# A change to a kernel

A Trainium2 kernel in raw Bass. Each change is traced through the code before it is run; then its result is given, and at the end why.

## The inputs

From the reference program:

~~~python
D_MODEL = 2048
BATCH = 1
SEQ = 256
DEPTH = 1
GLA_HEADS = 4
GLA_DK = 256
GLA_DV = 512
GLA_GATE_RANK = 16
GLA_GATE_TEMP = 16.0
GLA_CHUNK = 64
DSA_HEADS = 16
DSA_HEAD_DIM = 128
IDX_HEADS = 16
IDX_DIM = 64
DSA_TOPK = 256
DSA_QBLOCK = 128
MEM_LEN = 256
XATTN_HEADS = 4
XATTN_HEAD_DIM = D_MODEL // XATTN_HEADS
PEER_HEADS = 8
PEER_NKEYS = 128
PEER_NEXPERTS = PEER_NKEYS * PEER_NKEYS
PEER_KEY_DIM = 256
PEER_HALF = PEER_KEY_DIM // 2
PEER_TOPK = 16
PEER_BLOCK = 64
ROPE_THETA = 10000.0
RMS_EPS = 1e-6
IN_WIDTHS = (
    GLA_HEADS * GLA_DK,
    GLA_HEADS * GLA_DK,
    GLA_HEADS * GLA_DV,
    GLA_HEADS * GLA_DV,
    GLA_GATE_RANK,
    DSA_HEADS * DSA_HEAD_DIM,
    DSA_HEAD_DIM,
    DSA_HEAD_DIM,
    IDX_HEADS * IDX_DIM,
    IDX_DIM,
    IDX_HEADS,
    D_MODEL,
    D_MODEL,
)
IN_DIM = sum(IN_WIDTHS)
kernel_name = "hybrid_gla_dsa_peer_block"
_drawn_inputs = setup_inputs
def setup_inputs(seed: int = 0) -> dict:
    key = jax.random.key(seed)
    ks = jax.random.split(key, 24)
    f32 = jnp.float32
    D = D_MODEL
    L = DEPTH
    def nrm(k, shape, scale):
        return jax.random.normal(k, shape, f32) * scale
    def gain(k, shape):
        return 1.0 + 0.02 * jax.random.normal(k, shape, f32)
    return {
        "x": nrm(ks[0], (BATCH, SEQ, D), 1.0),
        "mem": nrm(ks[1], (BATCH, MEM_LEN, D), 1.0),
        "positions": jnp.broadcast_to(jnp.arange(SEQ, dtype=jnp.int32), (BATCH, SEQ)),
        "norm_mix_g": gain(ks[2], (L, D)),
        "w_in": nrm(ks[3], (L, D, IN_DIM), D ** -0.5),
        "gla_gate_w2": nrm(ks[4], (L, GLA_GATE_RANK, GLA_HEADS * GLA_DK), GLA_GATE_RANK ** -0.5),
        "gla_gate_b": nrm(ks[5], (L, GLA_HEADS * GLA_DK), 0.1),
        "gla_head_norm_g": gain(ks[6], (L, GLA_HEADS, GLA_DV)),
        "w_proj_gla": nrm(ks[7], (L, GLA_HEADS * GLA_DV, D), (GLA_HEADS * GLA_DV) ** -0.5),
        "w_proj_dsa": nrm(ks[8], (L, DSA_HEADS * DSA_HEAD_DIM, D), (DSA_HEADS * DSA_HEAD_DIM) ** -0.5),
        "w_out": nrm(ks[9], (L, D, D), D ** -0.5),
        "norm_x_g": gain(ks[10], (L, D)),
        "norm_mem_g": gain(ks[11], (L, D)),
        "w_xq": nrm(ks[12], (L, D, XATTN_HEADS * XATTN_HEAD_DIM), D ** -0.5),
        "w_xk": nrm(ks[13], (L, D, XATTN_HEADS * XATTN_HEAD_DIM), D ** -0.5),
        "w_xv": nrm(ks[14], (L, D, XATTN_HEADS * XATTN_HEAD_DIM), D ** -0.5),
        "w_xo": nrm(ks[15], (L, XATTN_HEADS * XATTN_HEAD_DIM, D), (XATTN_HEADS * XATTN_HEAD_DIM) ** -0.5),
        "norm_ffn_g": gain(ks[16], (L, D)),
        "peer_wq": nrm(ks[17], (L, D, PEER_HEADS * PEER_KEY_DIM), D ** -0.5),
        "peer_sub_keys": nrm(ks[18], (L, PEER_HEADS, 2, PEER_NKEYS, PEER_HALF), PEER_HALF ** -0.5),
        "peer_u": nrm(ks[19], (L, PEER_NEXPERTS, D), D ** -0.5),
        "peer_v": nrm(ks[20], (L, PEER_NEXPERTS, D), 0.5),
        "norm_final_g": gain(ks[21], (D,)),
    }
def setup_inputs(seed=0):
    import zlib
    import numpy as np
    out = dict(_drawn_inputs(seed))
    spreads = {}
    factors = {'gla_head_norm_g': 2.787,
     'norm_x_g': 4.819,
     'norm_mem_g': 3.886,
     'norm_final_g': 7.622,
     'norm_ffn_g': 5.867}
    for name, (base, spread) in spreads.items():
        noise = np.random.default_rng([zlib.crc32(name.encode()), seed]).standard_normal(out[name].shape)
        drawn = base * np.exp(spread * noise) if base else spread * noise
        out[name] = jnp.asarray(drawn.astype(out[name].dtype))
    for name, factor in factors.items():
        out[name] = (out[name] * factor).astype(out[name].dtype)
    return out
~~~

## The kernel

This version passes the check below. Parts that the changes do not touch are left out, as marked.

~~~python
from contextlib import ExitStack, contextmanager
import numpy as np
import concourse.bass as bass
from concourse import mybir
F32 = mybir.dt.float32
F32R = mybir.dt.float32r
I32 = mybir.dt.int32
U32 = mybir.dt.uint32
ALU = mybir.AluOpType
ACT = mybir.ActivationFunctionType
AX = mybir.AxisListType
P = 128
T = 256
TT = T // P
D = 2048
KT = D // P
CH = 256
UQ = 4
UK = KT // UQ
EPS = 1e-6
GLA_H, DK, DV, RANK = 4, 256, 512, 16
GATE_TEMP = 16.0
DSA_H, DH, IDX_H, IDX_D = 16, 128, 16, 64
TOPK = min(256, T // 4)
XH, XD = 4, D // 4
PEER_H, NKEYS, PTOP = 8, 128, 16
GROUPS = TT * PEER_H
# ... lines 28 to 34 stand in the diff
LATE_ROWS = 2 * PTOP * len(LATE)
LATE_STEP = 24
UNIT = 4
UNITS = T // UNIT
# ... lines 39 to 44 stand in the diff
                  ("d_q", DSA_H * DH), ("d_k", DH), ("d_v", DH), ("i_q", IDX_H * IDX_D), ("i_k", IDX_D), ("i_w", IDX_H),
                  ("gate_a", D), ("gate_b", D)):
    COL[_name] = _at
    _at += _w
IN_DIM = _at
IQ = 0
DQ = IQ + 2
GB = DQ + 4
GL = GB + 8
GA = GL + 12
XK = GA + 8
WO = XK + 4
XV = WO + 4
XQ = XV + 4
XO = XQ + 4
PQ = XO + 4
END = PQ + 4
LEVELS = (64, 32, 16, 8, 4, 2, 1)
C_IDENT = 0
C_MASK = P
C_COLS = C_MASK + P * len(LEVELS)
C_IOTA = C_COLS + 8
C_END = C_IOTA + NKEYS
INV_D, SGN_D, INV_I, SGN_I, EPSC = range(C_COLS, C_COLS + 5)
G_MIX, G_X, G_MEM, G_FFN, G_HEAD, G_BIAS, G_ROWS = 0, 16, 32, 48, 64, 80, 88
TWO_PI_1 = 6.28125
TWO_PI_2 = 0.00193500518798828125
# ... lines 72 to 77 left out
def constants():
# ... lines 79 to 89 left out
    c[:, C_IOTA:] = np.arange(NKEYS, dtype=np.float32)
    return c
class Chain:
    def __init__(self, eng, sem, apart):
        self.eng, self.sem, self.apart, self.base, self.n = eng, sem, apart, 0, 0
# ... lines 95 to 100 left out
    def loop(self, lo, hi, per):
        start = self.base + self.n
        with self.eng.Fori(lo, hi) as i:
# ... lines 104 to 107 left out
class Apart:
    def __init__(self, eng, met):
        self.eng, self.met, self.value = eng, met, eng.alloc_register("wait_value")
    def __call__(self, sem, value):
        if isinstance(value, int):
            wait(self.eng, sem, value)
# ... lines 114 to 117 left out
def wait(eng, sem, value):
    if not isinstance(value, int) or value > 0:
        eng.wait_ge(sem, value)
def hybrid_block(nc, a):
    ctx = ExitStack()
    sems = {}
    def sem(name):
        if name not in sems:
            sems[name] = ctx.enter_context(nc.semaphore(name))
        return sems[name]
    base = (nc.sbuf_base + 63) // 64 * 64
    K = 1024
    def sb(name, shape, at, dt=F32):
        return nc.alloc_sbuf_tensor_at("b_" + name, [P] + list(shape), dt, offset=base + int(at))[:]
    RAW, HI, LO, ACTV, ATTN, HT, SCR, MRG, WRK, SML = (0, 32 * K, 48 * K, 64 * K, 96 * K, 128 * K, 144 * K, 160 * K,
# ... lines 133 to 141 left out
    scr = sb("scr", [KT, T], SCR)
# ... lines 143 to 146 left out
    memN = sb("memN", [TT, D], SCR)
    memT = sb("memT", [KT, T], WRK)
    SMALLW = 3 * P + IDX_H + RANK
    ROWS = DH + IDX_H + RANK
# ... lines 151 to 165 left out
    qbuf = sb("qbuf", [2, 2, T], SCR)
    swap = sb("swap", [2, T], SCR + 4 * K)
    rot = sb("rot", [2, T], SCR + 6 * K)
    probs = sb("probs", [4, 3, P], SCR + 8 * K)
    cum = sb("cum", [2 * GLA_H, T], WRK)
    attn = sb("attn", [3, P], WRK + 8 * K)
    decay = [sb(f"decay{n}", [2, T], WRK + (9.5 + 2 * n) * K) for n in range(2)]
    osq = sb("osq", [4, T], WRK + 9.5 * K)
    gz = sb("gz", [8, T], SCR)
    ge = sb("ge", [8, T], SCR + 8 * K)
    qg = sb("qg", [2, T], SCR)
    kg = sb("kg", [2, T], SCR + 2 * K)
    onorm = sb("onorm", [4, T], SCR)
    vg = sb("vg", [TT, DV], SCR + 4 * K)
    swish = sb("swish", [4, T], SCR + 8 * K)
    zlev = [sb("zlev0", [2, T], SCR + 12 * K), sb("zlev1", [2, T], SCR + 14 * K), sb("zlev2", [2, T], WRK + 13.5 * K)]
    qx = sb("qx", [2, 4, T], SCR)
    px = sb("px", [2, TT, T], SCR + 8 * K)
    pxT = sb("pxT", [2, TT, T], SCR + 12 * K)
    hN = sb("hN", [TT, D], WRK)
    xnN = sb("xnN", [TT, D], HT)
    skN = sb("skN", [2 * PEER_H, P], MRG)
    skT = sb("skT", [2 * PEER_H, P], MRG + 8 * K)
    qp = sb("qp", [2, 2, T], MRG)
    sims = sb("sims", [GROUPS, 2, NKEYS], SCR)
    R = MRG + 4 * K
    sc2 = sb("sc2", [2, NKEYS], R + K)
    cand = sb("cand", [PTOP, PTOP], R + 2 * K)
    cand2 = sb("cand2", [PTOP, PTOP], R + 3 * K)
    u_ring = sb("u_ring", [RING, D], ACTV)
    u_first = sb("u_first", [RING // 2, D], RAW)
    spread = sb("spread", [TT, NKEYS, P], RAW)
# ... lines 198 to 203 stand in the diff
    e_lo = sb("e_lo", [2, BATCH, T], MRG + 8 * K, F32R)
    v_raw = [sb(f"v_raw{n}", [VCOLS], (HT if n < 2 else WRK + 4 * K) + n % 2 * 4 * K + n // 2 * 4 * K) for n in range(4)]
    v_hi = sb("v_hi", [2, VCOLS], SCR, F32R)
    v_lo = [sb(f"v_lo{n}", [VCOLS], at, F32R) for n, at in enumerate((SCR + 8 * K, SCR + 12 * K, WRK, WRK + 4 * K))]
    gfin = sb("gfin", [D], HT)
    consts = sb("consts", [C_END], SML)
    s1 = SML + 4 * ((C_END + 7) // 8 * 8)
    ones = sb("ones", [T], s1)
    gains = sb("gains", [G_ROWS], s1 + K)
    g_low = sb("g_low", [T], s1 + K + 384)
    rstd = sb("rstd", [T], s1 + 2 * K + 384)
    masked = sb("masked", [TT, P], s1 + 3 * K + 384)
    sg = sb("sg", [2, 2, T], s1 + 4 * K + 384)
    low_rows = sb("low_rows", [TT, RANK], s1 + 5 * K + 384)
    gain_rows = sb("gain_rows", [P], s1 + 4 * K + 384)
    w2 = sb("w2", [GLA_H * DK], WRK + 11.5 * K)
    isel_all = sb("isel_all", [2, GROUPS * PTOP], s1 + 4 * K + 384)
    w_all = sb("w_all", [GROUPS * PTOP], s1 + 6 * K + 384)
    turned = sb("turned", [3, T], SML + 4 * C_MASK)
    onehot = sb("onehot", [PTOP, PTOP], s1)
    idx_all = sb("idx_all", [GROUPS * PTOP], s1 + K + 384, U32)
    gates_all = sb("gates_all", [GROUPS * PTOP], s1 + 2 * K + 384)
    s0 = s1 + 3 * K + 384
    tv = sb("tv", [2, PTOP], s0)
    ti = sb("ti", [2, PTOP], s0 + 128, U32)
    tif = sb("tif", [2, PTOP], s0 + 256)
# ... lines 230 to 248 left out
    bank = [nc.alloc_psum_tensor(f"bank{n}", [P, 512], F32)[:] for n in range(8)]
# ... lines 250 to 265 left out
    def split_high(act, p, c):
        for q in range(UQ):
            act.wait_ge(w_landed[UQ * c + q], p * 16 + 16)
            wait(act, units_used, unit(p, c, q) - UQ + 1)
# ... lines 270 to 274 left out
    def multiply(pe, p, c, hi, lo, tokens_out=False, operand=None):
        wait(pe, bank_free[c], p)
        for q in range(UQ):
# ... lines 278 to 280 left out
            for n in range(2):
                for k in range(UK):
                    kt = UK * q + k
                    for t, (x, w) in enumerate(((hi, w_hi), (lo, w_hi), (hi, w_lo))):
# ... lines 285 to 288 left out
                        mm = pe.matmul(proj[c][:, n], lhs, rhs, start=(q == 0 and n == 0 and k == 0 and t == 0),
                                       stop=(q == UQ - 1 and k == UK - 1 and t == 2), skip_group_check=True)
            mm.then_inc(units_used, 1)
# ... lines 292 to 307 left out
    def squares(eng, tag, src, quarters, on_activation=True):
        for q in quarters:
            k = slice(4 * q, 4 * q + 4)
# ... lines 311 to 326 left out
    def norm_scale(dve, link, tag, src, row, quarters=range(4)):
        for q in quarters:
# ... lines 329 to 331 left out
            for k in range(4 * q, 4 * q + 4):
                ins = dve.scalar_tensor_tensor(out=scr[:, k], in0=src[:, k], scalar=gains[:, row + k:row + k + 1], in1=rstd,
# ... lines 334 to 345 left out
    def operand_low(eng, tag, src, hi, lo, pool=False, quarters=range(4)):
        for q in quarters:
            if (q in LOW_BY_POOL[tag]) == pool:
                eng.wait_ge(sem("operand_high"), nth(OPERANDS, tag, 4) + q + 1)
                s = slice(4 * q, 4 * q + 4)
                eng.tensor_tensor(lo[:, s], src[:, s], hi[:, s].bitcast(F32), ALU.subtract
                                  ).then_inc(sem("operand_low_pool" if pool else "operand_low"), 1)
    def operand_ready(eng, tag, quarters=4):
        for pool in (False, True):
            n = sum((q in LOW_BY_POOL[tag]) == pool for q in range(quarters))
            if n:
                eng.wait_ge(sem("operand_low_pool" if pool else "operand_low"), lows_before(tag, pool) + n)
    TURNED = ("x", "mem")
    def turn_in(pe, tag, src, steps=range(8)):
        before = nth(TURNED, tag, 8)
        for j in steps:
            wait(pe, sem("copied_in"), before + j - 3 if j > 3 else 0)
            for k in range(2):
                for t in range(TT):
                    mm = pe.transpose(bank[2 + j % 4][:, k * T + t * P:k * T + (t + 1) * P],
                                      src[:, t, (2 * j + k) * P:(2 * j + k + 1) * P], ident)
            mm.then_inc(sem("turned_in"), 1)
    def copy_in(act, tag, dst, steps=range(8)):
        before = nth(TURNED, tag, 8)
        for j in steps:
            act.wait_ge(sem("turned_in"), before + j + 1)
            act.activation(dst[:, 2 * j:2 * j + 2], bank[2 + j % 4].rearrange("p (k t) -> p k t", k=2),
                           ACT.Copy).then_inc(sem("copied_in"), 1)
    def row_tile(k, first=False):
        return u_first[:, k - RING // 2] if first and RING // 2 <= k < RING else u_ring[:, k % RING]
    def col_at(u):
        first = UNITS // 2
# ... lines 378 to 383 stand in the diff
        if maker == "pool":
            return pool
        return [u for u in range(UNITS) if u not in pool]
    def weights_of(b, x):
        return x[:, b % 2].rearrange("p i (a t) -> p i a t", a=TT), spread[:, :, b * BATCH:(b + 1) * BATCH].rearrange(
            "p a i t -> p i a t")
    def late_at(n):
        span = STEPS - 2 * PER_BATCH - LATE_STEP - 4
        return [m for m in range(LATE_ROWS) if LATE_STEP + span * m // LATE_ROWS == n]
    def over(eng, lo, hi, body):
        if hi - lo == 1:
            body(lo)
        else:
            with eng.Fori(lo, hi) as i:
                body(i)
    FIRST_DQ, LAST_DQ = 2 * DQ, 2 * GB - 1
    def chunk_in(s, lo, hi):
        return not isinstance(s, int) or lo <= s <= hi
    u_landed = [sem(f"u_landed{s}") for s in range(RING)]
    v_landed = [sem(f"v_landed{s}") for s in range(4)]
    w_in = a["w_in"][0]
    def square(name):
        return a[name][0]
    block = ctx.enter_context(nc.Block())
    @block.sync
    def _(sp):
        apart = Apart(sp, w_split)
        for half in range(2):
            d = slice(half * D // 2, (half + 1) * D // 2)
# ... lines 413 to 420 left out
        def stream(first, lo, hi, w, col=0):
            with sp.Fori(lo, hi) as i:
                load_pair(sp, apart, first + i, [(w, i * 2 * CH + col + c * CH) for c in range(2)])
        def gated(first, gate, w):
            with sp.Fori(0, 4) as i:
# ... lines 426 to 429 left out
        with sp.Fori(0, GLA_H) as h:
# ... lines 431 to 436 left out
        sp.wait_ge(sem("dotted"), PEER_H * PTOP)
# ... lines 438 to 446 left out
        with sp.Fori(1, NKEYS // (2 * BATCH)) as b:
            load_values(b)
        sp.wait_ge(sem("v_split"), 2 * NKEYS - 2)
# ... lines 450 to 457 left out
    def _(pool):
# ... lines 459 to 469 left out
        pool.wait_ge(sem("gla_operand"), GLA_H)
        pool.dma_start(memN, a["mem"][0].rearrange("(t p) d -> p t d", p=P)).then_inc(sem("mem_landed"), 16)
        operand_low(pool, "mem", scr, act_hi, act_lo, pool=True)
        operand_low(pool, "merged", merged, att_hi, att_lo, pool=True)
        operand_low(pool, "h2", scr, att_hi, att_lo, pool=True)
        pool.wait_ge(sem("cross_scored"), XH)
        pool.dma_start(skN, a["peer_sub_keys"][0].rearrange("h s n d -> n (h s) d")).then_inc(sem("keys_landed"), 16)
        operand_low(pool, "h3", scr, att_hi, att_lo, pool=True)
        normed(pool, "h3")
        pool.wait_ge(sem("h_rows"), 8)
        for t in range(TT):
            pool.dma_start(xnN[:, t], a["norm_ffn_g"][0].partition_broadcast(P)).then_inc(sem("ffn_gain_landed"), 16)
        u_rows = a["peer_u"][0]
        def gather_rows(g):
            pool.wait_ge(sem("routed"), g + 1)
            for k in range(PTOP):
                at = g * PTOP + k
                if at == 0:
                    pool.wait_ge(units_used, unit(PQ, 0))
                if at == RING // 2:
                    pool.wait_ge(w_split, unit(END, 0))
                if at == RING + RING // 2:
                    pool.wait_ge(units_used, unit(END, 0))
                if at >= RING:
                    pool.wait_ge(sem("dotted"), at - RING + 1)
                pool.indirect_dma_start(row_tile(k, g == 0), None, u_rows,
# ... lines 496 to 502 stand in the diff
                    at = UNIT * u + k
                    ins = pool.tensor_scalar(col_at(u)[:, k], consts[:, C_IOTA:], turned[:, 1, at:at + 1], None, ALU.is_equal)
                ins.then_inc(sem("cols_by_pool"), 1)
        gather_rows(0)
        pool.wait_ge(sem("sims_ready"), PEER_H)
        for g in range(1, EARLY):
            gather_rows(g)
        pool.wait_ge(sem("routed"), GROUPS)
        pool_cols()
        pool.wait_ge(sem("e_split"), 4)
        for m in range(LATE_ROWS):
            g, kind, k = LATE[m // (2 * PTOP)], m // PTOP % 2, m % PTOP
            if m >= 2:
                pool.wait_ge(sem("late_used"), m - 1)
            pool.indirect_dma_start(late_row[m % 2], None, (u_rows, a["peer_v"][0])[kind],
                                    bass.IndirectOffsetOnAxis(ap=idx_all[:, g * PTOP + k:g * PTOP + k + 1], axis=0)
                                    ).then_inc(sem(f"late_landed{m % 2}"), 16)
    @block.scalar
    def _(act):
        act.dma_start(consts, a["consts"]).then_inc(sem("consts_landed"), 16)
        for dst, src in ((gain_rows[G_MIX:G_X], a["norm_mix_g"][0].rearrange("(k p) -> k p", p=P)),
                         (gain_rows[G_X:G_MEM], a["norm_x_g"][0].rearrange("(k p) -> k p", p=P)),
                         (gain_rows[G_MEM:G_FFN], a["norm_mem_g"][0].rearrange("(k p) -> k p", p=P)),
                         (gain_rows[G_FFN:G_HEAD], a["norm_ffn_g"][0].rearrange("(k p) -> k p", p=P)),
                         (gain_rows[G_HEAD:G_BIAS], a["gla_head_norm_g"][0].rearrange("h (k p) -> (h k) p", p=P)),
                         (gain_rows[G_BIAS:G_ROWS], a["gla_gate_b"][0].rearrange("(k p) -> k p", p=P)),
# ... lines 529 to 555 left out
        def index_relu(s):
            for h in range(4 * s, 4 * s + 4):
                act.wait_ge(sem("idx_scored"), h + 1)
                wait(act, sem("idx_added"), h - 1)
# ... lines 560 to 587 left out
        def swap_queries(p, c):
            s = p * 2 + c
            multiplied(act, p, c)
            wait(act, sem("small_roped"), 2)
            wait(act, sem("roped"), s)
# ... lines 593 to 603 left out
        with act.Fori(4, GB) as p:
# ... lines 605 to 620 left out
        act.activation(ge, ge, ACT.Exp, scale=-1.0).then_inc(sem("gate_exp"), 1)
        act.wait_ge(sem("gate_exp"), 1)
        act.activation(ge, ge, ACT.Ln, bias=1.0).then_inc(sem("gate_ln"), 1)
        with act.Fori(1, 4) as i:
            gate_step(GB)(i)
        act.wait_ge(sem("gates_summed"), 1)
        def gla_head(h):
# ... lines 628 to 634 left out
            def evac_qk(p, c):
                multiplied(act, p, c)
                if c == 0:
                    wait(act, sem("gla_operand"), h)
# ... lines 639 to 665 left out
        with act.Fori(1, GLA_H) as h:
# ... lines 667 to 726 left out
        for h in range(XH):
            def evac(p, c, h=h):
                multiplied(act, p, c)
                wait(act, sem("cross_scored"), h - 1)
# ... lines 731 to 763 left out
        def peer_pair(p, i, last=False):
            def evac(p, c):
                multiplied(act, p, c)
                wait(act, sem("peer_scored"), i * 2 - 2 + c + 1)
                act.activation(qp[:, c], proj[c], ACT.Copy).then_inc(bank_free[c], 1)
            if i > 0:
                split_high(act, p, 1)
            evac(p, 0)
            if not last:
                split_high(act, p + 1, 0)
            evac(p, 1)
            for c in range(2):
                act.wait_ge(sem("peer_scored"), i * 2 + c + 1)
                view = bank[2 + c].rearrange("p (s t n) -> p s t n", s=2, t=TT)
                for t in range(TT):
                    dst = sims[:, bass.ds(i * 2 + (t * PEER_H + c), 1)].rearrange("p g s n -> p (g s) n")
                    ins = act.activation(dst, view[:, :, t], ACT.Copy)
                ins.then_inc(sem("sims_ready"), 1)
        act.wait_ge(sem("keys_ready"), 4)
        def gate_exp(g):
            act.wait_ge(sem("cands_ready"), g + 1)
            act.activation(egate, cv, ACT.Exp, bias=stat[:, 4:5], accum_out=stat[:, 5:6]).then_inc(sem("gate_exped"), 1)
        def copy_unit(u):
            act.wait_ge(sem("unit_spread"), u + 1)
            t, at = divmod(UNIT * u, P)
            act.activation(spread[:, t, :, at:at + UNIT].rearrange("p i t -> p t i"),
                           bank[u % 2].rearrange("p (t i) -> p t i", t=UNIT), ACT.Copy).then_inc(sem("spread_copied"), 1)
        apart_hot = Chain(act, sem("hot_step"), Apart(act, sem("consts_landed")))
        def distance(out, table, u):
            for k in range(UNIT):
                at = UNIT * u + k
                ins = act.activation(out[:, k], consts[:, C_IOTA:], ACT.Abs, scale=-1.0, bias=turned[:, table, at:at + 1])
            return ins
# ... lines 797 to 808 stand in the diff
            ins.then_inc(sem("rows_by_act"), 1)
            if u > 0:
                copy_unit(u - 1)
# ... lines 812 to 818 stand in the diff
        def expert_gelu(g):
            act.wait_ge(sem("dotted"), g * PTOP + PTOP)
            wait(act, sem("weights_ready"), g)
            act.activation(gelu, dots, ACT.Gelu_apprx_tanh).then_inc(sem("gelu_ready"), 1)
        def value_high(n):
            act.wait_ge(v_landed[n % 4], n // 4 * 16 + 16)
            if n >= 2:
                act.wait_ge(sem("v_high_used"), n - 1)
                act.wait_ge(sem("v_split"), n - 1)
            act.activation(v_hi[:, n % 2], v_raw[n % 4], ACT.Copy).then_inc(sem("v_high"), 1)
        def weights_high(b):
            if b >= 2:
                act.wait_ge(sem("v_used"), PER_BATCH * (b - 1))
            hi, w = weights_of(b, e_hi)
            act.activation(hi, w, ACT.Copy).then_inc(sem("e_high"), 1)
        peer_pair(PQ, 0)
        peer_pair(PQ + 1, 1)
        gate_exp(0)
        peer_pair(PQ + 2, 2)
        gate_exp(1)
        peer_pair(PQ + 3, 3, last=True)
# ... lines 840 to 864 stand in the diff
            if ahead in mine:
                act.wait_ge(sem("unit_spread"), max(UNITS // 2, ahead - COLS + 1))
                make_cols(ahead)
            copy_unit(u)
        act.wait_ge(sem("spread_copied"), UNITS)
        for n in range(STEPS):
            value_high(n)
            if n == 1:
                weights_high(0)
            if n % PER_BATCH == 2 and n // PER_BATCH + 1 < NKEYS // BATCH:
                weights_high(n // PER_BATCH + 1)
            for m in late_at(n - 2):
                if m % (2 * PTOP) == PTOP - 1:
                    act.wait_ge(sem("late_used"), m + 1)
                    act.activation(gelu, dots, ACT.Gelu_apprx_tanh).then_inc(sem("gelu_ready"), 1)
        for n in (0, 1, 4, 5, 2, 3, 6):
            act.wait_ge(sem("v_used"), 2 * NKEYS - 1 + n % 4 // 2)
            ins = act.activation(hN[:, n // 4, n % 4 * 512:(n % 4 + 1) * 512], bank[n], ACT.Square, accum_out=gsum[:, n:n + 1])
        ins.then_inc(sem("out_squares"), 1)
        act.wait_ge(sem("out_summed"), 1)
        act.activation(stat[:, 6:8], stat[:, 6:8], ACT.Sqrt, scale=1.0 / D, bias=const(EPSC)).then_inc(sem("out_root"), 1)
    @block.tensor
    def _(pe):
        pe.wait_ge(sem("consts_landed"), 16)
        for half in range(2):
            pe.wait_ge(sem(f"x_landed{half}"), 16)
            turn_in(pe, "x", xN, range(4 * half, 4 * half + 4))
# ... lines 892 to 898 left out
        def small(out, lhs, rhs):
            for k in range(KT):
                normed(pe, "x", k // 4 + 1)
                mm = pe.matmul(out, lhs(k), rhs(k), start=(k == 0), stop=(k == KT - 1))
            return mm
        small(bank[2][:, 0:T], lambda k: small_w[:, k, 0:P], lambda k: scr[:, k]).then_inc(sem("small_done"), 1)
        small(bank[3][:, 0:T], lambda k: small_w[:, k, P:2 * P], lambda k: scr[:, k]).then_inc(sem("small_done"), 1)
        for t in range(TT):
            mm = small(bank[4][:, t * ROWS:(t + 1) * ROWS], lambda k: scr[:, k, t * P:(t + 1) * P],
                       lambda k: small_w[:, k, 2 * P:])
        mm.then_inc(sem("small_done"), 1)
        operand_ready(pe, "x")
        def index_scores(s):
            if s == 0:
                pe.wait_ge(sem("small_roped"), 2)
                pe.wait_ge(sem("small_copied"), 1)
                for t in range(TT):
                    mm = pe.transpose(bank[7][0:RANK, t * P:(t + 1) * P], low_rows[:, t], ident)
                mm.then_inc(sem("low_turned"), 1)
            pe.wait_ge(sem("roped"), s + 1)
            for h in range(4 * s, 4 * s + 4):
                wait(pe, sem("idx_relued"), h - 3)
                c, n, x = s % 2, h // 2 % 2, slice(IDX_D * (h % 2), IDX_D * (h % 2 + 1))
# ... lines 922 to 933 left out
        def dsa_turn(j, par):
            for hh in range(2):
                n = 2 * par + hh
                pe.wait_ge(sem("dsa_probs"), j * 2 + hh + 1)
                for b in range(3):
                    mm = pe.transpose(bank[2 + n][:, b * P:(b + 1) * P], probs[:, n, b], ident)
                mm.then_inc(sem("dsa_turned"), 1)
        def dsa_values(j, par):
            for hh in range(2):
                n, b = 2 * par + hh, bank[6 + hh]
                pe.wait_ge(sem("dsa_probsT"), j * 2 + hh + 1)
                wait(pe, sem("dsa_operand"), j * 2 + hh - 1)
# ... lines 946 to 962 left out
        with pe.Fori(4, GB) as p:
# ... lines 964 to 979 left out
        for n in range(8):
            mm = pe.matmul(bank[2 + n // 2][:, (n % 2) * T:(n % 2 + 1) * T], w2[0:RANK, n * P:(n + 1) * P], g_low[0:RANK],
                           start=True, stop=True)
        mm.then_inc(sem("gate_logits"), 1)
# ... lines 984 to 987 left out
        def gla_head(h):
            def scores(lo, hi):
                for lev in range(lo, hi):
# ... lines 991 to 993 left out
                    wait(pe, sem("gla_added"), h * 9 + lev - 2)
                    z = zlev[lev % 3] if lev < 8 else None
                    for blk in range(1 if lev == 0 else 2):
                        s = slice(blk * P, (blk + 1) * P)
                        for d in range(2):
                            lhs, rhs = (kg[:, d, s], qg[:, d, s]) if lev == 8 else (
                                z[:, d, s], z[:, d, P:T] if lev == 0 else z[:, d, s])
                            mm = pe.matmul(b[:, s], lhs, rhs, start=(d == 0), stop=(d == 1))
                    mm.then_inc(sem("gla_scored"), 1)
# ... lines 1003 to 1013 left out
            wait(pe, sem("gla_operand"), h)
            for e in range(4):
# ... lines 1016 to 1018 left out
                mm = pe.matmul(b[:, o + P:o + T], vg[:, 1, e * P:(e + 1) * P], attn[:, 2], start=False, stop=True,
                               skip_group_check=True)
            mm.then_inc(sem("gla_out"), 1)
            for e in range(4):
                pe.wait_ge(sem("gla_squares"), h * 2 + e // 2 + 1)
                mm = pe.matmul(bank[5][:, 0:T], ones[:, 0:P], osq[:, e], start=(e == 0), stop=(e == 3))
            mm.then_inc(sem("gla_sums"), 1)
        gla_head(0)
        with pe.Fori(1, GLA_H) as h:
# ... lines 1028 to 1057 left out
        def cross_logits(h):
            pe.wait_ge(bank_free[1], XQ + h + 1)
            for t in range(TT):
                for k in range(4):
                    mm = pe.matmul(bank[2 + h % 2][:, t * T:(t + 1) * T], qx[:, h % 2, k, t * P:(t + 1) * P], kcT[:, 4 * h + k],
                                   start=(k == 0), stop=(k == 3))
            mm.then_inc(sem("cross_scored"), 1)
        def cross_turn(h):
            pe.wait_ge(sem("cross_probs"), h + 1)
            for m in range(2):
                for t in range(TT):
                    mm = pe.transpose(bank[4 + h % 2][:, m * T + t * P:m * T + (t + 1) * P], px[:, h % 2, t, m * P:(m + 1) * P],
                                      ident)
            mm.then_inc(sem("cross_turned"), 1)
        def cross_values(h):
            pe.wait_ge(sem("cross_probsT"), h + 1)
            wait(pe, sem("cross_operand"), h)
            for e in range(4):
                for m in range(2):
                    o = h * XD + e * P
                    mm = pe.matmul(bank[6 + e // 2][:, (e % 2) * T:(e % 2 + 1) * T], vcN[:, m, o:o + P], pxT[:, h % 2, m],
                                   start=(m == 0), stop=(m == 1))
            mm.then_inc(sem("cross_out"), 1)
# ... lines 1081 to 1098 left out
        def turn_rows(steps):
            for j in steps:
# ... lines 1101 to 1103 left out
                for k in range(4):
                    mm = pe.transpose(bank[2 + j % 4][:, k * P:(k + 1) * P], hT[:, (j % 4) * 4 + k, t * P:(t + 1) * P], ident)
                mm.then_inc(sem("rows_turned"), 1)
        turn_rows(range(8))
        norm_sum(pe, "h3")
        for g in range(2 * PEER_H):
            if g % 4 == 0:
                pe.wait_ge(sem("h_rows"), 5 + g // 4)
            mm = pe.transpose(bank[2 + g // 4][:, (g % 4) * P:(g % 4 + 1) * P], skN[:, g], ident)
            if g % 4 == 3:
                mm.then_inc(sem("keys_turned"), 1)
        def peer_pair(i):
# ... lines 1116 to 1119 left out
            for c in range(2):
                pe.wait_ge(bank_free[c], i + PQ + 1)
                wait(pe, sem("sims_ready"), i * 2 + c - 1)
                for s in range(2):
                    for t in range(TT):
                        o = (s * TT + t) * NKEYS
                        mm = pe.matmul(bank[2 + c][:, o:o + NKEYS], qp[:, c, s, t * P:(t + 1) * P],
                                       skT[:, bass.ds(i * 4 + 2 * c + s, 1)].rearrange("p g n -> p (g n)"), start=True, stop=True)
                mm.then_inc(sem("peer_scored"), 1)
        peer_pair(0)
        with pe.Fori(1, 4) as i:
            peer_pair(i)
        def turn_tables(n, tables, t, copied):
            wait(pe, sem("spread_copied"), copied)
            for k, src in enumerate(tables):
                mm = pe.transpose(bank[0][:, k * P:(k + 1) * P], src[:, t * P:(t + 1) * P], ident)
            mm.then_inc(sem("tables_in_bank"), 1)
            pe.wait_ge(sem("tables_turned"), n + 1)
        def spread_unit(u):
            by_act, by_pool = cols_of("act"), cols_of("pool")
            if u >= 2:
                pe.wait_ge(sem("spread_copied"), u - 1)
            if u in by_act:
                pe.wait_ge(sem("cols_by_act"), by_act.index(u) + 1)
            else:
                pe.wait_ge(sem("cols_by_pool"), by_pool.index(u) + 1)
            if u < UNITS // 2:
                pe.wait_ge(sem("rows_by_act"), u + 1)
# ... lines 1148 to 1155 stand in the diff
                mm = pe.matmul(bank[n], ident, hN[:, n // 4, n % 4 * 512:(n % 4 + 1) * 512], start=True, stop=False,
                               skip_group_check=True)
            return mm
        def values(b, last=False):
            for n in range(4 * BATCH):
                if n % PER_BATCH == 0:
                    pe.wait_ge(sem("e_split"), b * 2 + n // PER_BATCH + 1)
                pe.wait_ge(sem("v_high"), b * 4 * BATCH + n + 1)
                slot, i, v = n // (2 * BATCH), n // 2 % BATCH, n % 2
                for parts, x, done in (((e_hi, e_lo), v_hi[:, v], "v_high_used"), ((e_hi,), v_lo[n % 4], "v_used")):
                    if done == "v_used":
                        pe.wait_ge(sem("v_split"), b * 4 * BATCH + n + 1)
                    for t in range(TT):
                        for e in parts:
                            for m in range(2):
                                mm = pe.matmul(bank[4 * t + 2 * v + m], e[:, slot, i, t * P:(t + 1) * P],
                                               x[:, m * 512:(m + 1) * 512], start=False,
                                               stop=(last and n >= 4 * BATCH - 2 and done == "v_used"), skip_group_check=True)
# ... lines 1174 to 1187 stand in the diff
        seed(range(2)).then_inc(sem("seeded"), 1)
        with pe.Fori(0, NKEYS // (2 * BATCH) - 1) as b:
            values(b)
        pe.wait_ge(sem("late_used"), LATE_ROWS)
        for n in range(4):
            pe.matmul(bank[4 + n], ident, late_sum[:, n * 512:(n + 1) * 512], start=False, stop=False, skip_group_check=True)
        values(NKEYS // (2 * BATCH) - 1, last=True)
    @block.vector
    def _(dve):
        link = Chain(dve, sem("vector_step"), Apart(dve, sem("ones_ready")))
        dve.memset(ones, 1.0).then_inc(sem("ones_ready"), 1)
        dve.wait_ge(sem("copied_in"), 8)
        squares(dve, "x", hT, (1, 3), on_activation=False)
        sum_tiles(dve, "x")
        dve.wait_ge(sem("gains_ready"), 1)
        norm_scale(dve, link, "x", hT, G_MIX)
        operand_low(dve, "x", scr, act_hi, act_lo)
        split_low(dve, 0, 0)
        dve.wait_ge(sem("gains_landed"), 16 * 7)
        link(dve.tensor_copy(pos_f, pos_i))
        for inv, sin_t, cos_t in ((INV_D, sin_d, cos_d), (INV_I, sin_i, cos_i)):
            link(dve.tensor_scalar(angle, pos_f, const(inv), None, ALU.mult))
            for tab, shift in ((sin_t, 0.0), (cos_t, 0.25)):
                link(dve.tensor_scalar(turns, angle, 1.0 / (2 * np.pi), shift, ALU.mult, ALU.add))
                link(dve.tensor_scalar(turns, turns, ROUND, None, ALU.add))
                link(dve.tensor_scalar(turns, turns, ROUND, None, ALU.subtract))
                link(dve.scalar_tensor_tensor(out=tab, in0=turns, scalar=-TWO_PI_1, in1=angle, op0=ALU.mult, op1=ALU.add))
# ... lines 1215 to 1232 left out
        def index_add(s):
            if s == 0:
                dve.wait_ge(sem("small_copied"), 1)
            for h in range(4 * s, 4 * s + 4):
                dve.wait_ge(sem("idx_relued"), h + 1)
                wait(dve, sem("idx_added"), h)
# ... lines 1239 to 1341 left out
        def gla_head(h):
# ... lines 1343 to 1348 left out
            def level_z(lev):
                m = P >> lev
                dve.wait_ge(sem("gla_decay"), h * 8 + lev + 1)
                wait(dve, sem("gla_scored"), h * 9 + lev - 2)
# ... lines 1353 to 1459 left out
        def cross_low(h):
            dve.wait_ge(sem("cross_high"), h + 1)
            for n in range(2):
                o = slice(4 * h + 2 * n, 4 * h + 2 * n + 2)
# ... lines 1464 to 1502 left out
        def route(g):
            at = slice(g * PTOP, (g + 1) * PTOP)
            top16(*[(tv[:, s], ti[:, s], sims[:, g, s], sc2[:, s]) for s in range(2)])
            wait(dve, sem("gate_exped"), g)
            link(dve.tensor_copy(tif, ti),
                 dve.tensor_tensor(cand, tv[:, 0].unsqueeze(2).broadcast_to(wide), tv[:, 1].unsqueeze(1).broadcast_to(wide),
                                   ALU.add))
            top16((cv, ci, cand.rearrange("p a b -> p (a b)"), cand2.rearrange("p a b -> p (a b)")))
            dve.tensor_scalar(stat[:, 4:5], cv[:, 0:1], -1.0, None, ALU.mult).then_inc(sem("cands_ready"), 1)
            link(dve.tensor_scalar(cpart[:, 0], ci, 4, None, ALU.logical_shift_right),
                 dve.tensor_scalar(cpart[:, 1], ci, PTOP - 1, None, ALU.bitwise_and))
            link(dve.tensor_copy(cpartf, cpart))
            hot = (onehot, cand2)
            link(*[dve.tensor_tensor(hot[s], cpartf[:, s].unsqueeze(2).broadcast_to(wide), iota, ALU.is_equal)
                   for s in range(2)])
            link(*[dve.tensor_tensor(hot[s], hot[s], tif[:, s].unsqueeze(1).broadcast_to(wide), ALU.mult) for s in range(2)])
            link(*[dve.tensor_reduce(isel_all[:, s, at], hot[s], AX.X, ALU.add) for s in range(2)])
            dve.scalar_tensor_tensor(out=idx_all[:, at], in0=isel_all[:, 0, at], scalar=float(NKEYS), in1=isel_all[:, 1, at],
                                     op0=ALU.mult, op1=ALU.add).then_inc(sem("routed"), 1)
            dve.wait_ge(sem("gate_exped"), g + 1)
            link(dve.reciprocal(stat[:, 5:6], stat[:, 5:6]))
            link(dve.tensor_scalar(gates_all[:, at], egate, stat[:, 5:6], None, ALU.mult))
# ... lines 1525 to 1530 left out
        def weigh(g):
            at = bass.ds(g * PTOP, PTOP)
            dve.wait_ge(sem("gelu_ready"), g + 1)
            dve.tensor_tensor(w_all[:, at], gelu, gates_all[:, at], ALU.mult).then_inc(sem("weights_ready"), 1)
        def mark_rows(u):
            dve.wait_ge(sem("unit_spread"), max(UNITS // 2, u - ROWS_HELD + 1))
            for k in range(UNIT):
                at = UNIT * u + k
                ins = dve.tensor_scalar(row_hot[:, u % ROWS_HELD, k], consts[:, C_IOTA:], turned[:, 0, at:at + 1],
                                        turned[:, 2, at:at + 1], ALU.is_equal, ALU.mult)
# ... lines 1541 to 1552 left out
        def late_step(m):
            g, kind, k = LATE[m // (2 * PTOP)], m // PTOP % 2, m % PTOP
            row = late_row[m % 2]
# ... lines 1556 to 1559 left out
            if kind == 0:
                dve.tensor_tensor_reduce(row, row, xnN[:, 1], 1.0, 0.0, ALU.mult, ALU.add, dots[:, k:k + 1]
                                         ).then_inc(sem("late_used"), 1)
                return
            w = w_all[:, g * PTOP + k:g * PTOP + k + 1]
            dve.wait_ge(sem("late_used"), m)
            if m == PTOP:
                dve.wait_ge(sem("e_split"), 8)
                dve.tensor_scalar(late_sum, row, w, None, ALU.mult).then_inc(sem("late_used"), 1)
            else:
                dve.scalar_tensor_tensor(out=late_sum, in0=row, scalar=w, in1=late_sum, op0=ALU.mult, op1=ALU.add
                                         ).then_inc(sem("late_used"), 1)
        run(PQ, 0, 1, nothing)
        norm_rows(0)
        run(PQ, 1, 2, nothing)
        dve.wait_ge(sem("sims_ready"), 1)
        route(0)
        split_low(dve, PQ + 2, 1)
        norm_rows(1)
        split_low(dve, PQ + 3, 0)
        dve.wait_ge(sem("sims_ready"), 2)
        route(1)
        evacuating(dve, split_low, PQ + 3, nothing, last=True)
        dot_rows(0, 0)
        link(dve.memset(w_all[:, EARLY * PTOP:], 0.0))
        dve.wait_ge(sem("sims_ready"), PEER_H)
        route(2)
        weigh(0)
        route(3)
        for g in range(1, EARLY - 1):
            dot_rows(g, g // PEER_H)
            route(g + 3)
# ... lines 1592 to 1598 stand in the diff
            value_low(n)
            if n == 1:
                weights_low(0)
            if n % PER_BATCH == 3 and n // PER_BATCH + 1 < NKEYS // BATCH:
                weights_low(n // PER_BATCH + 1)
            for m in late_at(n):
                late_step(m)
        dve.wait_ge(sem("v_used"), 2 * NKEYS)
        link(dve.tensor_copy(hN[:, 1, 3 * 512:], bank[7]))
        link(dve.tensor_tensor_reduce(hN[:, 1, 3 * 512:], hN[:, 1, 3 * 512:], hN[:, 1, 3 * 512:], 1.0, 0.0, ALU.mult, ALU.add,
                                      gsum[:, 7:8]))
        dve.wait_ge(sem("out_squares"), 1)
        dve.tensor_reduce(stat[:, 6:8], gsum.rearrange("p (t n) -> p t n", t=TT), AX.X, ALU.add).then_inc(sem("out_summed"), 1)
        dve.wait_ge(sem("out_root"), 1)
        link(dve.reciprocal(stat[:, 0:2], stat[:, 6:8]))
        dve.wait_ge(sem("final_gain_landed"), 16)
        for t in range(TT):
            for n in range(4):
                c = slice(n * 512, (n + 1) * 512)
                dve.scalar_tensor_tensor(out=hN[:, t, c], in0=bank[4 * t + n], scalar=stat[:, t:t + 1], in1=gfin[:, c],
                                         op0=ALU.mult, op1=ALU.mult).then_inc(sem("out_ready"), 1)
    ctx.close()
DSA_PER = 14
GLA_PER = 8
_INS = ['x', 'mem', 'positions', 'norm_mix_g', 'w_in', 'gla_gate_w2', 'gla_gate_b', 'gla_head_norm_g', 'w_proj_gla',
        'w_proj_dsa', 'w_out', 'norm_x_g', 'norm_mem_g', 'w_xq', 'w_xk', 'w_xv', 'w_xo', 'norm_ffn_g', 'peer_wq',
        'peer_sub_keys', 'peer_u', 'peer_v', 'norm_final_g']
# ... lines 1626 to 1636 left out
~~~

## The check

Each version is built for the chip and then run in the instruction-level simulator with its race detector on. The run must end, and the outputs must be finite and agree with the reference within bounds. A version can fail by a data race, a semaphore race, a deadlock, NaN or inf, wrong values, a read of memory that it has not written, or a refusal by the build. The simulator fills memory that was never written with NaN and refuses most reads of bytes that still belong to an earlier tile.

## Change 1, to the kernel above

~~~diff
--- before.py
+++ after.py
@@ -28,7 +28,7 @@
 RING = 8
 BATCH = 4
 VCOLS = D // 2
-LATE = tuple(range(GROUPS - 2, GROUPS))
+LATE = tuple(range(GROUPS - 3, GROUPS))
 EARLY = LATE[0]
 STEPS = 2 * NKEYS
 PER_BATCH = 2 * BATCH
@@ -39,6 +39,7 @@
 KEPT = 8
 COLS = 6
 ROWS_HELD = 2
+MADE_AHEAD = 4
 COL = {}
 _at = 0
 for _name, _w in (("g_q", GLA_H * DK), ("g_k", GLA_H * DK), ("g_v", GLA_H * DV), ("g_r", GLA_H * DV), ("g_low", RANK),
@@ -198,6 +199,7 @@
     late_row = [sb(f"late_row{n}", [D], RAW + n * 64 * K) for n in range(2)]
     late_sum = sb("late_sum", [D], RAW + 8 * K)
     row_hot = sb("row_hot", [ROWS_HELD, UNIT, NKEYS], MRG)
+    row_ahead = sb("row_ahead", [MADE_AHEAD, UNIT, NKEYS], SCR)
     col_ring = sb("col_ring", [COLS, UNIT, NKEYS], MRG + 4 * K)
     col_kept = sb("col_kept", [KEPT, UNIT, NKEYS], SCR)
     e_hi = sb("e_hi", [2, BATCH, T], MRG, F32R)
@@ -378,6 +380,8 @@
         if u < first:
             return col_ring[:, 2 + u % (COLS - 2)]
         return col_kept[:, u - first] if u < first + KEPT else col_ring[:, (u - first - KEPT) % COLS]
+    def row_at(u):
+        return row_ahead[:, u] if u < MADE_AHEAD else row_hot[:, u % ROWS_HELD]
     def cols_of(maker):
         rest = range(UNITS // 2 + KEPT, UNITS)
         pool = [u for u in rest if (u - UNITS // 2) % 4 != 3]
@@ -496,7 +500,7 @@
                                         bass.IndirectOffsetOnAxis(ap=idx_all[:, at:at + 1], axis=0)
                                         ).then_inc(u_landed[k % RING], 16)
         def pool_cols():
-            pool.wait_ge(sem("tables_turned"), 2)
+            pool.wait_ge(sem("tables_turned"), 3)
             for u in cols_of("pool"):
                 pool.wait_ge(sem("unit_spread"), max(UNITS // 2, u - COLS + 1))
                 for k in range(UNIT):
@@ -797,12 +801,17 @@
         def make_cols(u):
             apart_hot(distance(col_at(u), 1, u))
             act.activation(col_at(u), col_at(u), ACT.Relu, scale=-1.0, bias=1.0).then_inc(sem("cols_by_act"), 1)
-        def make_unit(u):
-            row = row_hot[:, u % ROWS_HELD]
-            wait(act, sem("unit_spread"), u - ROWS_HELD + 1)
+        def mark_unit(u):
+            row = row_at(u)
+            if u >= MADE_AHEAD:
+                wait(act, sem("unit_spread"), u - ROWS_HELD + 1)
             apart_hot(distance(row, 0, u), distance(col_at(u), 1, u))
             act.activation(col_at(u), col_at(u), ACT.Relu, scale=-1.0, bias=1.0).then_inc(sem("cols_by_act"), 1)
             apart_hot(act.activation(row, row, ACT.Relu, scale=-1.0, bias=1.0))
+        def make_unit(u):
+            row = row_at(u)
+            if u >= MADE_AHEAD:
+                mark_unit(u)
             for k in range(UNIT):
                 at = UNIT * u + k
                 ins = act.activation(row[:, k], row[:, k], ACT.Copy, scale=turned[:, 2, at:at + 1])
@@ -812,7 +821,7 @@
         def turn_over(n, tables):
             act.wait_ge(sem("tables_in_bank"), n + 1)
             lo, hi = tables
-            at = slice(0, P) if n == 0 else slice(P, T)
+            at = slice(0, P) if n < 2 else slice(P, T)
             act.activation(turned[:, lo:hi, at], bank[0][:, 0:(hi - lo) * P].rearrange("p (n t) -> p n t", n=hi - lo), ACT.Copy
                            ).then_inc(sem("tables_turned"), 1)
             act.wait_ge(sem("tables_turned"), n + 1)
@@ -840,25 +849,31 @@
         expert_gelu(0)
         gate_exp(2)
         gate_exp(3)
-        with act.Fori(1, 8) as g:
+        for g in range(1, 8):
             expert_gelu(g)
             gate_exp(g + 3)
-        turn_over(0, (0, 3))
+            if g == 4:
+                act.wait_ge(sem("routed"), PEER_H)
+                turn_over(0, (0, 2))
+            if g in (5, 6):
+                mark_unit(2 * (g - 5))
+                mark_unit(2 * (g - 5) + 1)
+        turn_over(1, (2, 3))
         made = 0
         for g in range(7, EARLY - 1):
             if g > 7:
                 expert_gelu(g)
                 gate_exp(g + 3)
-            for u in range(made, min(made + (4 if g == 7 else 6), UNITS // 2)):
+            for u in range(made, min(made + (MADE_AHEAD + 4 if g == 7 else 6), UNITS // 2)):
                 make_unit(u)
                 made = u + 1
         copy_unit(UNITS // 2 - 1)
-        turn_over(1, (0, 2))
+        turn_over(2, (0, 2))
         act.wait_ge(sem("routed"), GROUPS)
         for u in range(UNITS // 2, UNITS // 2 + KEPT):
             make_cols(u)
         expert_gelu(EARLY - 1)
-        turn_over(2, (2, 3))
+        turn_over(3, (2, 3))
         mine = [u for u in cols_of("act") if u >= UNITS // 2 + KEPT]
         for u in range(UNITS // 2, UNITS):
             ahead = u + COLS - 2
@@ -1148,8 +1163,7 @@
             else:
                 pe.wait_ge(sem("rows_by_vector"), u + 1 - UNITS // 2)
             for k in range(UNIT):
-                mm = pe.matmul(bank[u % 2][:, k * P:(k + 1) * P], col_at(u)[:, k], row_hot[:, u % ROWS_HELD, k], start=True,
-                               stop=True)
+                mm = pe.matmul(bank[u % 2][:, k * P:(k + 1) * P], col_at(u)[:, k], row_at(u)[:, k], start=True, stop=True)
             mm.then_inc(sem("unit_spread"), 1)
         def seed(banks):
             for n in banks:
@@ -1174,14 +1188,16 @@
                     mm.then_inc(sem(done), 1)
         pe.wait_ge(sem("sims_ready"), PEER_H)
         seed(range(2, 8)).then_inc(sem("seeded"), 1)
+        pe.wait_ge(sem("routed"), PEER_H)
+        turn_tables(0, (isel_all[:, 0], isel_all[:, 1]), 0, 0)
         pe.wait_ge(sem("weights_ready"), PEER_H)
-        turn_tables(0, (isel_all[:, 0], isel_all[:, 1], w_all), 0, 0)
+        turn_tables(1, (w_all,), 0, 0)
         for u in range(UNITS // 2):
             spread_unit(u)
         pe.wait_ge(sem("routed"), GROUPS)
-        turn_tables(1, (isel_all[:, 0], isel_all[:, 1]), 1, UNITS // 2)
+        turn_tables(2, (isel_all[:, 0], isel_all[:, 1]), 1, UNITS // 2)
         pe.wait_ge(sem("weights_ready"), EARLY)
-        turn_tables(2, (w_all,), 1, UNITS // 2)
+        turn_tables(3, (w_all,), 1, UNITS // 2)
         for u in range(UNITS // 2, UNITS):
             spread_unit(u)
         pe.wait_ge(sem("spread_copied"), UNITS)
@@ -1592,7 +1608,7 @@
             weigh(g)
         dot_rows(EARLY - 1, 1)
         weigh(EARLY - 1)
-        dve.wait_ge(sem("tables_turned"), 3)
+        dve.wait_ge(sem("tables_turned"), 4)
         for u in range(UNITS // 2, UNITS):
             mark_rows(u)
         for n in range(STEPS):
~~~

### Trace

1. The hunks, in order.
- `LATE` goes from the last 2 groups to the last 3. With `GROUPS` = 2·8 = 16, LATE = (13,14,15), `EARLY` = 13 (was 14), `LATE_ROWS` = 96 (was 64).
- `MADE_AHEAD = 4` is new.
- `row_ahead` is new, [4, 4, 128] fp32 at SCR.
- `row_at(u)` is new and chooses `row_ahead` or `row_hot`.
- `pool_cols` waits `tables_turned` 3 instead of 2.
- `mark_unit` is split out of `make_unit`. Semaphores: `unit_spread`, `cols_by_act`, `hot_step`.
- `turn_over` uses columns 0:P for n < 2.
- The ACT loop over g = 1..7 is unrolled in Python, with an early `turn_over(0, (0, 2))` and four early units. Turns become 0..3.
- `spread_unit` reads `row_at(u)`.
- PE makes four table turns, the first after `routed` 8.
- DVE waits `tables_turned` 4.

2. Late schedule. `late_at` has span = 256 − 16 − 24 − 4 = 212. Row m = 0 falls at step 24, m = 48 at 24 + 106 = 130, m = 95 at 24 + 209 = 233. All 96 rows fall within the 256 steps, in order. Pool issues row m after `late_used` m − 1, so two buffers alternate. PE waits `late_used` 96, the number of increments that `late_step` makes (one per m). ACT's gelu at m = 15, 47 and 79 waits `late_used` 16, 48 and 80. The body of `late_step` is partly left out, but these counts close.

3. `row_ahead` bytes. It takes 4·4·128·4 = 8192 bytes at SCR. `sims` is also at SCR, with 2·128·4 = 1 KiB per group, so `row_ahead` covers groups 0..7. Could a route still be reading them? ACT runs `act.wait_ge(sem("routed"), PEER_H)` at g = 4, before any `mark_unit`. The increment of `routed` sits at the end of `route(g)`, after `top16` has read `sims[:, g]` and its results have been used. Value 8 therefore means groups 0..7 have been read. Groups 8..15 lie at SCR + 8K and up. This closes.

4. Column slots for the early units. `col_at(0..3)` is `col_ring` slots 2..5, which are MRG + 8K to MRG + 16K. `cand` and `cand2`, still live in routing, are at MRG + 6K to MRG + 8K, and `sc2` is at MRG + 5K; no overlap. `skT` is at MRG + 8K, read by PE's peer matmuls. Those end before `sims_ready` 8, which comes before the first late-phase route. Unit 4 takes slot 2 again and waits `unit_spread` 3, so unit 0 has been read. This closes.

5. Does the early turn wait on itself? ACT at g = 4 does `expert_gelu(4)`, then `gate_exp(7)`, then waits `routed` 8. DVE at its g = 4 does `dot_rows(4)` then `route(7)`, whose `routed` increment precedes its wait for `gate_exped` 8. ACT has already issued `gate_exp(7)`. `turn_over(0)` then needs `tables_in_bank` 1, from PE after `routed` 8 and `sims_ready` 8. Neither side holds up the other.

6. Turn numbers. PE turns 0 (both `isel` tables, t = 0), 1 (`w_all`, t = 0), 2 (`isel`, t = 1), 3 (`w_all`, t = 1). ACT's `turn_over` calls are 0 with (0,2), 1 with (2,3), 2 with (0,2), 3 with (2,3). Slices: n = 0, 1 go to 0:P, n = 2, 3 go to P:T. Each PE turn waits `tables_turned` n + 1 before the next reuse of bank 0. Pool's wait of 3 covers table 1 for t = 1, and DVE's 4 covers all. The scale Copy in `make_unit` reads `turned[:, 2]` after `turn_over(1)` has waited for 2. This closes.

7. Making the units. ACT's second loop is `for g in range(7, EARLY - 1)`, so g = 7..11. At g = 7, `make_unit` covers 0..7; then 6 each for g = 8, 9, 10, 11 gives 14, 20, 26, 32. `UNITS // 2` = 64 // 2 = 32, so all first-half units are made. For u < 4 `make_unit` skips `mark_unit`, which ran at g = 5 (units 0, 1) and g = 6 (units 2, 3). `cols_by_act` therefore still rises in unit order. From u = 4 on, `row_hot` is protected by the `unit_spread` wait.

8. Now the trips that depend on `EARLY` but are not edited. DVE calls `route(0)`, `route(1)`, `route(2)`, `route(3)`, then:
`for g in range(1, EARLY - 1):` / `dot_rows(g, g // PEER_H)` / `route(g + 3)`.
With EARLY = 14 the loop ran g = 1..12 and routed 4..15, in all 16 groups. With EARLY = 13 it runs g = 1..11 and routes 4..14. After the loop come only `dot_rows(EARLY - 1, 1)` and `weigh(EARLY - 1)`. Is group 15 routed anywhere else? The printed sequence from `run(PQ, 0, 1, nothing)` to the `STEPS` loop, with the hunk filling lines 1592 to 1598, has no other `route` call. The passing code's 16 calls also account for exactly the 16 groups. The final `routed` value is 15.

9. ACT agrees: `gate_exp` runs for 0..3, then 4..10 in the unrolled loop, then g = 8..11 gives 11..14. There is no `gate_exp(15)`, so `cands_ready` 16 is neither waited for nor produced. DVE and ACT thus match each other and no earlier stall arises from this pair.

10. Who needs `routed` 16? Pool: `pool.wait_ge(sem("routed"), GROUPS)` after gathering groups 0..12, which itself only needs 13. PE: `pe.wait_ge(sem("routed"), GROUPS)` after the 32 first-half units. ACT: `turn_over(2, (0, 2))` waits `tables_in_bank` 3, which PE's turn 2 would give, behind that wait; ACT's own `routed` 16 wait stands after it.

11. Can anything still release them? DVE finishes `dot_rows(12)` and `weigh(12)`: Pool's gathers and ACT's `expert_gelu(EARLY - 1)` are needed for the latter. `expert_gelu(12)` stands after ACT's blocked `turn_over(2)`, so `weigh(12)` already blocks on `gelu_ready` 13. Even past it DVE would need `tables_turned` 4. DVE has no later `route`. PE, Pool, ACT and DVE are all stopped.

12. Forecast. The early row buffer in `sims`' bytes was the riskiest new access and is ordered by the `routed` 8 wait. The certain fault is the missing sixteenth route: `routed` stops at 15 while three engines wait, directly or behind PE, for 16. The count is the same on every schedule, so the run should hang. No race or wrong read was found that precedes it.

Verdict before the run: it deadlocks (chance of passing: 3 in 100).

### Result

The version deadlocked.

~~~text
DeadlockException: Deadlock detected!
simulate(): machine quiescent with 7 timeline(s) still parked — deadlock:
  The program has branches, so an instruction said to be still to come may never run.
  Core 0: PL is stuck at I-2567 (EventSemaphore, just before kernel.py:508): routed (Sem147) is 15 and must be >= 16. Everything found on this core that adds to it has run; DVE I-19243 (TensorScalarPtr, kernel.py:1536) is the last in program order.
  Core 0: PE is stuck at I-15326 (EventSemaphore, just before kernel.py:1150): routed (Sem147) is 15 and must be >= 16. Everything found on this core that adds to it has run; DVE I-19243 (TensorScalarPtr, kernel.py:1536) is the last in program order.
  Core 0: DVE is stuck at I-19284 (TensorTensor, kernel.py:1550): gelu_ready (Sem214) is 12 and must be >= 13. ACT I-5675 (Activation, kernel.py:831) would add 1, but comes 44 instructions after I-5622, where ACT is stuck; 3 more instructions would add to it.
  Core 0: ACT is stuck at I-5622 (Activation, kernel.py:825): tables_in_bank (Sem215) is 2 and must be >= 3. PE I-15328 (Matmult, kernel.py:1150) would add 1, but comes 2 instructions after I-15326, where PE is stuck; 1 more instruction would add to it.
  Core 0: SP is stuck at I-1451 (DMACopy, kernel.py:449): v_split (Sem130) is 0 and must be >= 1. DVE I-19447 (TensorTensor, kernel.py:1564) would add 1, but comes 130 instructions after I-19284, where DVE is stuck; 255 more instructions would add to it.
~~~

## Trying a fix

Steps 8 to 11 found this: `routed` 15 against 16 on PL and PE is the missing `route(15)`; `tables_in_bank` 2, `gelu_ready` 12 and `v_split` 0 follow behind PE. Step 9's absent `gate_exp(15)` is the same slip on ACT, so both need the remaining groups before the stalls.

~~~diff
--- before.py
+++ after.py
@@ -868,4 +868,6 @@
                 make_unit(u)
                 made = u + 1
+        for g in range(EARLY + 2, GROUPS):
+            gate_exp(g)
         copy_unit(UNITS // 2 - 1)
         turn_over(2, (0, 2))
@@ -1607,4 +1609,6 @@
             route(g + 3)
             weigh(g)
+        for g in range(EARLY + 2, GROUPS):
+            route(g)
         dot_rows(EARLY - 1, 1)
         weigh(EARLY - 1)
~~~

Both added loops run for group 15 only, giving 16 routes and 16 `gate_exp` calls. DVE reaches `route(15)` after `weigh(11)`, whose gelu ACT has issued; ACT then waits for `cands_ready` 16, which needs neither the last copy nor Pool. PE gets `routed` 16 before turn 2. The late phase, now 96 rows, never ran and rests partly on left-out lines, so a second fault there is the main risk. Chance of passing: 87 in 100.

The patched version passed the check.

The run confirms that, with sixteen routes, every wait is met and the 96 late rows and `row_ahead` pass; it was not run on a chip. The patch cures the fault and gives up no part of the change. It orders `route(15)` ahead of `dot_rows(EARLY - 1, 1)` and `gate_exp(15)` ahead of `copy_unit(UNITS // 2 - 1)`. Neither hunk was tested alone. The forecast leans on left-out lines for the late phase, and says so.

## Why change 1 failed

The calls that cover a fixed set of groups, in a loop or outside it, must add up to the same set wherever the split point stands. Here the trips followed `EARLY` while the waits were written against `GROUPS`; before the change, `EARLY` at 14 made the two agree. `route` also waits `gate_exped` g + 1, so the vector engine and ACT have to be extended together.

A chip would be harmed too: the waits are in the code, and no instruction exists to satisfy them; the Trainium skill's page "Debugging Trainium Hangs" names unsatisfiable waits as a cause of hangs. Not run on a chip.

The trace in hindsight. Steps 8 to 11 decided it, and their chain through PE, ACT and the vector engine matches the message.

Step 8 says "The passing code's 16 calls also account for exactly the 16 groups"; 4 explicit calls plus 12 loop trips is 16, which holds. Step 2's 96 rows hold as well.

Two sentences of the trace are false, and neither touches the verdict. Step 3 puts the increment of `routed` at the end of `route(g)`, but the wait for `gate_exped` and two more `link` lines follow it, as step 5 has it; the increment still comes after the reads of `sims[:, g]`. Step 11 opens by saying that the vector engine finishes `weigh(12)`; it stops there, as the same step goes on to say and the message shows.

Step 8 reads a printed sequence of calls, but the bodies of helpers such as `dot_rows` and `value_low` are left out, and the message settles it: everything that adds to `routed` has run. Step 2's increments lean on left-out lines of `late_step`; the hang came before them, but the patched version keeps 96 rows and its run ended. Steps 3 and 4 are settled for the simulator by the patched version, which keeps `row_ahead` and the early units.

To carry over. When a constant that sets a split point is moved, recount every loop bounded by it, and compare the total increments with waits written against a different constant, here `GROUPS`.
